# A change to a kernel

A Trainium2 kernel in raw Bass. Each change is traced through the code before it is run; then its result is given, and at the end why.

## The inputs

From the reference program:

~~~python
D_MODEL = 1024
BATCH = 1
SEQ = 1024
DEPTH = 1
N_META = 16
MIX_WIDTH = D_MODEL
MIX_A = MIX_WIDTH // 2
MIX_B = MIX_WIDTH - MIX_A
N_POOL_GROUPS = 4
POOL_GROUP_DIM = MIX_A // N_POOL_GROUPS
POOL_WINDOWS = (2, 4, 8, 16)
N_CONV_HEADS = 8
CONV_WIDTH = 3
MIX_IN = MIX_A + 3 * MIX_B
N_PEER_HEADS = 8
N_KEYS = 128
N_EXPERTS = N_KEYS * N_KEYS
D_QUERY = 256
D_QUERY_HALF = D_QUERY // 2
PEER_TOPK = 16
TOKEN_BLOCK = 128
EPS = 1e-6
kernel_name = "hymba_pool_shortconv_peer_layer"
_drawn_inputs = setup_inputs
def setup_inputs(seed: int = 0) -> dict:
    key = jax.random.key(seed)
    ks = jax.random.split(key, 16)
    f32 = jnp.float32
    nrm = lambda k, shape, scale: jax.random.normal(k, shape, f32) * scale
    gain = lambda k, shape: 1.0 + 0.02 * jax.random.normal(k, shape, f32)
    return {
        "x": jax.random.normal(ks[0], (BATCH, SEQ, D_MODEL), f32),
        "meta_tokens": nrm(ks[1], (N_META, D_MODEL), 1.0),
        "norm_mix_g": gain(ks[2], (DEPTH, D_MODEL)),
        "w_in": nrm(ks[3], (DEPTH, D_MODEL, MIX_IN), D_MODEL ** -0.5),
        "pool_w": nrm(ks[4], (DEPTH, N_POOL_GROUPS, POOL_GROUP_DIM, POOL_GROUP_DIM), POOL_GROUP_DIM ** -0.5),
        "pool_scale": 1.0 + 0.1 * jax.random.normal(ks[5], (DEPTH, MIX_A), f32),
        "conv_w": nrm(ks[6], (DEPTH, CONV_WIDTH, MIX_B), CONV_WIDTH ** -0.5),
        "norm_a_g": gain(ks[7], (DEPTH, MIX_A)),
        "norm_b_g": gain(ks[8], (DEPTH, MIX_B)),
        "w_out": nrm(ks[9], (DEPTH, MIX_WIDTH, D_MODEL), MIX_WIDTH ** -0.5),
        "norm_ffn_g": gain(ks[10], (DEPTH, D_MODEL)),
        "w_query": nrm(ks[11], (DEPTH, D_MODEL, N_PEER_HEADS * D_QUERY), D_MODEL ** -0.5),
        "sub_keys": nrm(ks[12], (DEPTH, N_PEER_HEADS, 2, N_KEYS, D_QUERY_HALF), D_QUERY_HALF ** -0.5),
        "expert_u": nrm(ks[13], (DEPTH, N_EXPERTS, D_MODEL), D_MODEL ** -0.5),
        "expert_v": nrm(ks[14], (DEPTH, N_EXPERTS, D_MODEL), 0.5),
        "norm_final_g": gain(ks[15], (D_MODEL,)),
    }
def setup_inputs(seed=0):
    import zlib
    import numpy as np
    out = dict(_drawn_inputs(seed))
    spreads = {}
    factors = {'meta_tokens': 2.734,
     'norm_a_g': 30.076,
     'norm_b_g': 31.472,
     'norm_final_g': 23.553,
     'norm_ffn_g': 16.868}
    for name, (base, spread) in spreads.items():
        noise = np.random.default_rng([zlib.crc32(name.encode()), seed]).standard_normal(out[name].shape)
        drawn = base * np.exp(spread * noise) if base else spread * noise
        out[name] = __import__('jax').numpy.asarray(drawn.astype(out[name].dtype))
    for name, factor in factors.items():
        out[name] = (out[name] * factor).astype(out[name].dtype)
    return out
~~~

## The kernel

This version passes the check below. Parts that the changes do not touch are left out, as marked.

~~~python
import concourse.bass as bass
from concourse import mybir
from concourse.alu_op_type import AluOpType as ALU
from contextlib import ExitStack
import numpy as np
FP32 = mybir.dt.float32
U32 = mybir.dt.uint32
BF16 = mybir.dt.bfloat16
ACT = mybir.ActivationFunctionType
AX = mybir.AxisListType
P = 128
D = 1024
KD = D // P
SEQ, META = 1024, 16
GW = 256
GT = GW // P
GRPS = SEQ // GW
COLS = GW + META
TILES = SEQ // P
NG = 4
HEADS, KEYS, TOPK = 8, 128, 16
HP = 2 * HEADS
HK = HEADS * TOPK
EPS = 1e-6
LOWEST = -3.0e38
BASE = (512, 0, 256, 768)
DENSE_TILES = 4
DT = DENSE_TILES * P
GATHERED = TILES - DENSE_TILES
DENSE_GROUP = {1: 0, 2: 1}
GATHERED_RANK = {0: 0, 1: 1, 6: 2, 7: 3}
SCATTER_RANK = 2
DENSE_RANK = {3: 0, 4: 1, 5: 2}
TABLED = len(DENSE_RANK)
SUB = 2 * P
WSLOTS = 4
RING = 8
PAIRS = 4
CAND = 64
HOTS = 8
HOTBUFS = 3
BATCHES = TABLED * P // HOTS
CHUNK = 32
STAGES = 2
CHUNKS = DT // CHUNK
FIRST_CHUNK = P // CHUNK
TABLE_CHUNKS = CHUNKS - FIRST_CHUNK
ZEROED = 4
GJ = 4
HALF_GROUPS = KEYS // GJ
VJ = 8
GROUPS = KEYS // VJ
SUMS = 2 * DENSE_TILES
USLOTS = 4
GSLOTS = VJ + 2
EARLY = GSLOTS
BETWEEN = 6
AFTER_BATCH = [8 * x + 5 for x in range(BETWEEN)]
FILL = (("conv0", 4.0), ("conv1", 4.0), ("conv2", 4.0), ("conv3", 4.0), ("gate", 4.0), ("y", 6.0), ("outp", 20.0), ("query", 66.0))
HOT_FILL = 1.0
DENSE_SPEED = 1.03
FIRST_FILL = 22.0
def program(nc, hT, x_rows, w_all, sub_keys, pool_w, small, rows_g, expert_u, expert_v, uT, out):
    h2_d = nc.dram_tensor("h2_scratch", (TILES, P, D), FP32, kind="Internal").ap()
    xf_d = nc.dram_tensor("xf_scratch", (TILES, P, D), FP32, kind="Internal").ap()
    xfT_d = nc.dram_tensor("xfT_scratch", (P, KD, DT), FP32, kind="Internal").ap()
    g_d = nc.dram_tensor("gate_tables", (HALF_GROUPS, P, CHUNKS, GJ * CHUNK), FP32, kind="Internal").ap()
    v_rows = expert_v.rearrange("(i j) d -> i (j d)", j=KEYS)
    steps = [("sumsq", 0, 0)] + [("pa", 0, i) for i in range(4)]
    for n in range(GRPS):
        more = n + 1 < GRPS
        steps += [("bcv", n, i) for i in range(4)]
        steps += [("sumsq", n + 1, 0)] if more else []
        steps += [("bcv", n, i) for i in range(4, 6)]
        steps += [("pool", n, 0)] + ([("pa", n + 1, 0)] if more else [])
        steps += [("ynorm", n, 0)] + ([("pa", n + 1, 1)] if more else [])
        steps += [("outp", n, t) for t in range(GT)]
        steps += [("pa", n + 1, i) for i in (2, 3)] if more else []
        steps += [("turn", n, t) for t in range(GT)]
        steps += [("query", n, i) for i in range(4)] + [("score", n, i) for i in range(2 * GT)]
    position = {s: i for i, s in enumerate(steps)}
    evictor = ["dve" if s[0] == "outp" else "act" for s in steps]
    emptied_count = [evictor[:i + 1].count(e) for i, e in enumerate(evictor)]
    uses, freed = [], 0
    for kind, n, i in steps:
        if kind == "pa" and i % 2 == 1:
            uses.append((i // 2, "step", position[kind, n, i] + 1))
        elif kind == "bcv":
            uses.append((2 + i, "step", position[kind, n, i] + 1))
        elif kind == "outp" and i == 0:
            for s in range(3):
                freed += 1
                uses.append((8 + s, "freed", freed))
            uses.append((11, "step", position["outp", n, GT - 1] + 1))
        elif kind == "query":
            freed += 1
            uses.append((12 + 2 * i, "freed", freed))
# ... lines 98 to 103 left out
    ROWS = [("u", 0), ("u", 1), ("v", 0), ("u", 2), ("v", 1), ("u", 3), ("v", 2), ("v", 3)]
    first_row = {s: HK * i for i, s in enumerate(ROWS)}
    LAST_ROW = HK * len(ROWS)
    ctx = ExitStack()
    with ctx:
        def sb(name, shape, dt=FP32):
            return ctx.enter_context(nc.sbuf_tensor(name, shape, dt))
        def sem(name):
            return ctx.enter_context(nc.semaphore(name))
        ARENA = 34528
        arena = sb("arena", [P, ARENA])
        def at(offset, *shape):
            n = int(np.prod(shape))
            assert offset + n <= ARENA, (offset, shape)
            v = arena[:, offset:offset + n]
            return v.rearrange("p (a b) -> p a b", a=shape[0]) if len(shape) == 2 else v
# ... lines 120 to 122 left out
        SQ = 12288 + 2 * KD * COLS
        sq, h2b = at(SQ, KD, COLS), at(SQ, GT, D)
        PROJ = SQ + KD * COLS
        projb = at(PROJ, 12, COLS)
        xt = [at(PROJ + 8 * COLS, D), at(PROJ + 20 * COLS, D)]
        abuf = [at(PROJ + 12 * COLS + 4 * COLS * i, 4, COLS) for i in range(2)]
        REST = PROJ + 20 * COLS + D
        yT = at(REST, KD, GW)
        tA, tB = at(REST + 2048, COLS), at(REST + 2048 + COLS, COLS)
        REST += 2048 + 2 * COLS
        std = at(REST, 2 * GW)
        xfb = at(REST + 512, GT, D)
        squared = at(REST + 2560, D // 2).bitcast(BF16)
# ... lines 136 to 154 left out
        ident = sb("ident", [P, P])
# ... lines 156 to 168 left out
        gate = sb("gate", [P, HK])
# ... lines 170 to 173 left out
        dots = sb("dots", [P, 2, HK])
        gsum = sb("gsum", [P, 2, GATHERED * HEADS])
        col = sb("col", [P, 16])
        smalls = sb("smalls", [P, 32])
        psum = ctx.enter_context(nc.psum_tensor("pairs", [P, PAIRS, 1024], FP32))
        bank = [psum[:, n // 2, (n % 2) * 512:(n % 2 + 1) * 512] for n in range(8)]
        s_bank, o_bank, g_bank = bank[0:4], bank[4:8], bank[0:4]
        score_bank = [o_bank[x % 4] if x < EARLY else s_bank[x % 4] for x in range(KEYS)]
        g_mix, pscale = smalls[:, 0:8], smalls[:, 8:12]
        convw = smalls[:, 12:24].rearrange("p (w c) -> p w c", w=3)
        g_ab = smalls[:, 24:32]
        eps = col[:, 0:1]
# ... lines 186 to 190 left out
        w_freed = sem("w_freed")
        xT_loaded = [sem(f"xT_loaded{i}") for i in range(2)]
        xt_loaded = [sem(f"xt_loaded{i}") for i in range(GT)]
        x_squared = sem("x_squared")
        squares = sem("squares")
        pe_step = sem("pe_step")
        act_emptied = sem("act_emptied")
        dve_emptied = sem("dve_emptied")
        emptied = {"act": act_emptied, "dve": dve_emptied}
        std_ready = sem("std_ready")
        xn_ready = sem("xn_ready")
        pooled = sem("pooled")
        conv_done = sem("conv_done")
        y_ready = sem("y_ready")
        xf_ready = sem("xf_ready")
        kept = [sem(f"kept{i}") for i in range(GT)]
        xfT_kept = sem("xfT_kept")
        keyed = sem("keyed")
# ... lines 209 to 220 left out
        s_shifted = sem("s_shifted")
        s_exped = sem("s_exped")
# ... lines 223 to 248 left out
        def full(step):
            return position[step] + 1
        def empty(step):
            return emptied_count[position[step]]
        def of_tile(d, t):
            return d[t, :, :]
        g_flat = g_d.rearrange("g p c n -> (g p c n)").unsqueeze(1)
        zeros = junk[:].rearrange("p a b -> p (a b)").bitcast(FP32)[:, 0:FIRST_CHUNK * GJ * CHUNK]
        LAST_STEP = len(steps)
        ACT_STEPS = evictor.count("act")
        COST = {"keys": 6.8, "cands": 1.4, "pairs": 6.2, "digits": 3.4, "pick": 3.9, "keep": 1.5, "spread": 1.5, "row": 1.35}
        def ranking_of(r):
            return ([("keys", r, q) for q in range(4)] + [("cands", r, 0)] + [("pairs", r, q) for q in range(2)]
                    + [("digits", r, 0)] + [("pick", r, q) for q in range(4)] + [("keep", r, 0)])
# ... lines 263 to 282 left out
        QUERY_US = 14.2
        exp_after = None
        for n in range(GRPS):
# ... lines 286 to 290 left out
            for where, us in FILL:
                plan[n, where] = take(us)
                if ("keep", SCATTER_RANK, 0) in plan[n, where]:
                    i = plan[n, where].index(("keep", SCATTER_RANK, 0))
                    ranked_at = sum(COST[u[0]] for u in plan[n, where][:i + 1])
                    late_by = int((ranked_at + 2.0) / QUERY_US)
                    exp_after = {"conv0": ("bcv", n, 1), "conv1": ("bcv", n, 2), "conv2": ("bcv", n, 3), "conv3": ("bcv", n, 4),
                                 "gate": ("bcv", n, 5), "y": ("bcv", n, 5), "outp": ("ynorm", n, 0),
                                 "query": ("query", n, min(late_by, 3))}[where]
        assert not to_rank
        scatter_to = rows
# ... lines 302 to 323 left out
        items = [("gate", a, 0) if kind == "tile" else ("sum", a, n) for kind, a, n in dense]
# ... lines 325 to 344 left out
        for kind, a, b in order:
# ... lines 346 to 364 left out
            def load_x(n):
                if n >= 2:
                    sp.wait_ge(pe_step, full(("query", n - 2, 3)))
                    if n - 2 in DENSE_GROUP:
                        sp.wait_ge(xfT_kept, 16 * (DENSE_GROUP[n - 2] + 1))
                sp.dma_start(xnT[n % 2], hT[:, :, BASE[n]:BASE[n] + COLS]).then_inc(xT_loaded[n % 2], 16)
            loads = [0]
            def load_w():
                k = loads[0]
                loads[0] += 1
                if k >= WSLOTS:
                    _, by, count = uses[k - WSLOTS]
                    sp.wait_ge(pe_step if by == "step" else w_freed, count)
                sp.dma_start(wslot[k % WSLOTS].rearrange("p k n -> p (k n)"), w_all[uses[k][0], :, :]).then_inc(w_loaded[k % WSLOTS], 16)
# ... lines 379 to 395 left out
            def load_u(x):
                if x >= USLOTS:
                    sp.wait_ge(s_full, x - USLOTS + 1)
                sp.dma_start(uslot[:, x % USLOTS, :], uT[x, :, :]).then_inc(u_in[x % USLOTS], 16)
            def load_v(g, j):
                if g > 0:
                    sp.wait_ge(o_full, g * SUMS)
                x = g * VJ + j
                sp.dma_start(vrows[:, j, :], v_rows[:, x * D:(x + 1) * D]).then_inc(v_in[j], 16)
            def load_gates(h):
                if h >= 2:
                    sp.wait_ge(w_ready, GJ * (h - 2) + GJ)
                sp.dma_start(gtab[h % 2].rearrange("p c j t -> p c (j t)"), g_d[h, :, :, :]).then_inc(g_in[h % 2], 16)
# ... lines 409 to 458 left out
            def scatter(h):
                if h == 0:
                    pool.wait_ge(zeroed, 16 * ZEROED)
                    pool.wait_ge(s_gates, 1)
                else:
                    pool.wait_ge(scattered, 16 * TOPK * h)
                for k in range(h * TOPK, (h + 1) * TOPK):
                    nc.gpsimd.indirect_dma_start(out=g_flat, out_offset=bass.IndirectOffsetOnAxis(ap=place[:, k:k + 1], axis=0),
                                                 in_=gate[:, k:k + 1], in_offset=None, compute_op=ALU.add).then_inc(scattered, 16)
            def load_xf(t):
                pool.wait_ge(kept[t % GT], 32 * (1 if t < GT else GRPS))
                if t >= 2:
                    pool.wait_ge(rows_used, first_row["u", t - 2] + HK)
                pool.dma_start(xf[:, t % 2, :], of_tile(xf_d, DENSE_TILES + t)).then_inc(xf_in[t % 2], 16)
# ... lines 473 to 492 left out
        def _(pe):
# ... lines 494 to 496 left out
            def next_w():
                k = used[0]
                used[0] += 1
                pe.wait_ge(w_loaded[k % WSLOTS], 16 * (k // WSLOTS) + 16)
                return wslot[k % WSLOTS]
            def chunk(out_, w, c, xn):
                for k in range(KD):
                    last = nc.tensor.matmul(out_, w[:, k, c * P:(c + 1) * P], xn[:, k, :], start=(k == 0), stop=(k == KD - 1))
                return last
            for s, (kind, n, i) in enumerate(steps):
# ... lines 507 to 523 left out
                elif kind == "pool":
                    if n == 0:
                        pe.wait_ge(const_in, 64)
                    for g in range(NG):
                        pe.wait_ge(pooled, n * NG + g + 1)
                        last = nc.tensor.matmul(pair[:, g * GW:(g + 1) * GW], poolw[:, g, :], yT[:, g, :], start=True, stop=True)
                elif kind == "ynorm":
                    pe.wait_ge(squares, n + 1)
                    for c in range(2):
                        for k in range(NG):
                            last = nc.tensor.matmul(pair[:, c * GW:(c + 1) * GW], ones[:], sq[:, c * NG + k, 0:GW],
                                                    start=(k == 0), stop=(k == NG - 1))
                elif kind == "outp" and i == 0:
                    pe.wait_ge(emptied[evictor[s + 1 - PAIRS]], emptied_count[s + 1 - PAIRS])
                    both = [pair, psum[:, (s + 1) % PAIRS, :]]
                    for q in range(4):
                        w = next_w()
                        for t in range(GT):
                            for k in range(KD):
                                if q == 0 and t == 0:
                                    pe.wait_ge(y_ready, KD * n + k + 1)
                                last = nc.tensor.matmul(both[t][:, q * SUB:(q + 1) * SUB], yT[:, k, t * P:(t + 1) * P], w[:, k, :],
                                                        start=(k == 0), stop=(k == KD - 1))
                            if q == 3 and t == 0:
                                last.then_inc(pe_step, 1)
                        if q < 3:
                            last.then_inc(w_freed, 1)
                    last.then_inc(pe_step, 1)
                    continue
                elif kind == "outp":
                    continue
                elif kind == "turn":
                    pe.wait_ge(xf_ready, n * GT + i + 1)
                    for k in range(KD):
                        last = nc.tensor.transpose(pair[:, k * P:(k + 1) * P], xfb[:, i, k * P:(k + 1) * P], ident[:])
                elif kind == "query":
                    if i == 0:
                        pe.wait_ge(act_emptied, empty(("turn", n, GT - 1)))
                    for c in range(4):
                        if c % 2 == 0:
                            w = next_w()
                        last = chunk(pair[:, c * GW:(c + 1) * GW], w, c % 2, xnT[n % 2][:, :, 0:GW])
                        if c == 1:
                            last.then_inc(w_freed, 1)
                elif kind == "score":
                    if i == 0:
                        pe.wait_ge(act_emptied, empty(("query", n, 3)))
                    t, m = i // 2, i % 2
                    for c in range(HEADS):
# ... lines 573 to 582 left out
            def score_tile(x):
                pe.wait_ge(u_in[x % USLOTS], 16 * (x // USLOTS) + 16)
                if x >= 4:
                    pe.wait_ge(act_ready, x - 3)
                for k in range(KD):
                    last = nc.tensor.matmul(score_bank[x], uslot[:, x % USLOTS, k * P:(k + 1) * P], xfT[:, k, :],
                                            start=(k == 0), stop=(k == KD - 1))
                last.then_inc(s_full, 1)
# ... lines 591 to 611 left out
            for kind, a, n in dense:
# ... lines 613 to 615 left out
                else:
# ... lines 617 to 621 left out
                    for j in range(VJ):
                        x = g * VJ + j
                        if n == 0:
                            pe.wait_ge(v_in[j], 16 * g + 16)
                            pe.wait_ge(w_ready, x + 1)
                        last = nc.tensor.matmul(o_bank[n % 4], gated[:, x % GSLOTS, t * P:(t + 1) * P], vrows[:, j, half * 512:(half + 1) * 512],
                                                start=(j == 0), stop=(j == VJ - 1))
                    last.then_inc(o_full, 1)
        @block.scalar
        def _(act):
            act.wait_ge(const_dve, 3)
            def square_x(n):
                act.wait_ge(xT_loaded[n % 2], 16 * (n // 2) + 16)
                if n >= 2:
                    for t in range(GT):
                        act.wait_ge(kept[t], 32 * (n - 1))
                nc.scalar.activation(sq, xnT[n % 2], ACT.Square).then_inc(x_squared, 1)
            def load_xt(n, t):
                if t == 0:
                    act.wait_ge(conv_done, NG * n + NG)
                elif n > 0:
                    act.wait_ge(dve_emptied, GT * n)
                act.dma_start(xt[t], of_tile(x_rows, BASE[n] // P + t)).then_inc(xt_loaded[t], 16)
            square_x(0)
            act.wait_ge(small_in, 16)
            for kind, n, i in steps:
                if kind == "outp":
                    if i == 0:
                        for t in range(GT):
                            act.wait_ge(dve_emptied, GT * n + t + 1)
                            nc.scalar.activation(squared, h2b[:, t, :], ACT.Square, accum_out=col[:, 1 + t:2 + t])
                            act.drain()
                            nc.scalar.activation(col[:, 5 + t:6 + t], col[:, 1 + t:2 + t], ACT.Sqrt, bias=eps, scale=1.0 / D).then_inc(std_ready, 1)
                    continue
                if kind == "bcv" and i == 2 and n + 1 < GRPS:
                    square_x(n + 1)
                if kind == "turn":
                    act.wait_ge(xf_ready, GT * n + i + 1)
                    tile = BASE[n] // P + i
                    act.dma_start(of_tile(h2_d, tile), h2b[:, i, :]).then_inc(kept[i], 16)
                    act.dma_start(of_tile(xf_d, tile), xfb[:, i, :]).then_inc(kept[i], 16)
                if kind == "query" and i == 0:
                    act.wait_ge(y_ready, KD * n + KD)
                if kind == "score" and n > 0:
                    act.wait_ge(keyed, 4 * (GT * (n - 1) + i // 2) + 4)
                act.wait_ge(pe_step, full((kind, n, i)))
                pair = psum[:, position[kind, n, i] % PAIRS, :]
                halves = pair.rearrange("p (c t) -> p c t", c=2)[:, :, 0:COLS]
                if kind == "sumsq":
                    if n > 1:
                        act.wait_ge(y_ready, KD * (n - 1))
                    nc.scalar.activation(std[:, 0:COLS], pair[:, 0:COLS], ACT.Sqrt, bias=eps, scale=1.0 / D).then_inc(act_emptied, 1)
                elif kind == "pa":
                    nc.scalar.activation(abuf[n % 2][:, i, :], pair[:, 0:COLS], ACT.Copy).then_inc(act_emptied, 1)
                elif kind == "bcv":
                    nc.scalar.activation(projb[:, 2 * i:2 * i + 2, :], halves, ACT.Copy).then_inc(act_emptied, 1)
                elif kind == "pool":
                    for g in range(NG):
                        last = nc.scalar.activation(abuf[n % 2][:, g, 0:GW], pair[:, g * GW:(g + 1) * GW], ACT.Copy, scale=pscale[:, g:g + 1])
                    last.then_inc(act_emptied, 1)
                    act.drain()
                    if n > 0:
                        for t in range(GT):
                            act.wait_ge(kept[t], 32 * n)
                    nc.scalar.activation(sq[:, 0:NG, 0:GW], abuf[n % 2][:, :, 0:GW], ACT.Square)
                    act.wait_ge(conv_done, NG * n + NG)
                    nc.scalar.activation(sq[:, NG:KD, 0:GW], projb[:, 1:8:2, 0:GW], ACT.Square).then_inc(squares, 1)
                    for t in range(GT):
                        load_xt(n, t)
                elif kind == "ynorm":
                    if n + 1 < GRPS:
                        act.wait_ge(xn_ready, KD * (n + 2))
                    nc.scalar.activation(std, pair[:, 0:2 * GW], ACT.Sqrt, bias=eps, scale=1.0 / (NG * P)).then_inc(act_emptied, 1)
                elif kind == "turn":
                    nc.scalar.activation(xnT[n % 2][:, :, i * P:(i + 1) * P], pair.rearrange("p (k t) -> p k t", k=KD), ACT.Copy).then_inc(act_emptied, 1)
                    if i == GT - 1 and n in DENSE_GROUP:
                        act.wait_ge(act_emptied, empty((kind, n, i)))
                        c = DENSE_GROUP[n] * GW
                        act.dma_start(xfT_d[:, :, c:c + GW], xnT[n % 2][:, :, 0:GW]).then_inc(xfT_kept, 16)
                elif kind == "query":
                    to = projb[:, 4 * i:4 * i + 4, 0:GW] if i < 3 else abuf[n % 2][:, :, 0:GW]
                    nc.scalar.activation(to, pair.rearrange("p (c t) -> p c t", c=4), ACT.Copy).then_inc(act_emptied, 1)
                elif kind == "score":
                    nc.scalar.activation(scores[i // 2][:, (i % 2) * D:(i % 2 + 1) * D], pair, ACT.Copy).then_inc(act_emptied, 1)
                if (kind, n, i) == exp_after:
                    act.wait_ge(s_shifted, 1)
                    nc.scalar.activation(gate[:], gate[:], ACT.Exp).then_inc(s_exped, 1)
                if kind == "bcv" and n == 0 and i < ZEROED:
                    g = HALF_GROUPS // ZEROED
                    act.wait_ge(zero_ready, 1)
                    act.dma_start(g_d[i * g:(i + 1) * g, :, 0:FIRST_CHUNK, :].rearrange("g p c n -> p g (c n)"),
                                  zeros.unsqueeze(1).to_broadcast([P, g, FIRST_CHUNK * GJ * CHUNK])).then_inc(zeroed, 16)
            act.wait_ge(d_shifted, 1)
            nc.scalar.activation(route[:, 2, :, :], route[:, 2, :, :], ACT.Exp).then_inc(d_exped, 1)
            act.wait_ge(xfT_kept, 16 * len(DENSE_GROUP))
            for t in range(GT):
                act.wait_ge(kept[t], 32 * GRPS)
            for t in range(TABLED):
                act.wait_ge(turned, t + 1)
                nc.scalar.activation(routeT[:, :, t * P:(t + 1) * P], bank[4 + t][:, 0:3 * P].rearrange("p (m k) -> p m k", m=3), ACT.Copy).then_inc(turned_out, 1)
            act.drain()
            def first_hots(b):
                c = b % HOTBUFS
                if b >= HOTBUFS:
                    act.wait_ge(table_full, 2 * (b - HOTBUFS) + 2)
                for t in range(HOTS):
                    nc.scalar.activation(hots[:, c, 0, t, :], iota[:], ACT.Square, scale=-1.0, bias=routeT[:, 0, b * HOTS + t:b * HOTS + t + 1])
                act.drain()
                nc.scalar.activation(hots[:, c, 0], hots[:, c, 0], ACT.Relu, scale=-4.0, bias=ones[:, 0:1]).then_inc(hot_first, 1)
            def gelu_tile(x):
                if x >= GSLOTS:
                    act.wait_ge(o_full, SUMS * ((x - GSLOTS) // VJ + 1))
                act.wait_ge(s_full, x + 1)
                nc.scalar.activation(gated[:, x % GSLOTS, :], score_bank[x], ACT.Gelu).then_inc(act_ready, 1)
# ... lines 736 to 777 left out
        def _(dve):
# ... lines 779 to 781 left out
            def act_has(kind, n, i):
                dve.wait_ge(act_emptied, empty((kind, n, i)))
# ... lines 784 to 803 left out
            def candidates():
                sums_of = cand[:].rearrange("p (h c) -> p h c", c=CAND)
                both = tops[:].rearrange("p (h s) k -> p h s k", s=2)
                one, two = both[:, :, 0, :], both[:, :, 1, :]
                for start, a, na, nb in ((0, 0, 1, 16), (16, 1, 3, 8), (40, 4, 4, 4), (56, 8, 8, 1)):
                    shape = [P, HEADS, na, nb]
                    nc.vector.tensor_tensor(sums_of[:, :, start:start + na * nb].rearrange("p h (a b) -> p h a b", a=na),
                                            one[:, :, a:a + na].unsqueeze(3).to_broadcast(shape),
                                            two[:, :, 0:nb].unsqueeze(2).to_broadcast(shape), ALU.add)
                dve.drain()
# ... lines 814 to 852 left out
            def pick(q):
                hot = scratch[:].rearrange("p (h k a) -> p h k a", h=4, k=TOPK)
                nc.vector.tensor_tensor(hot, digit[:, 2 * q:2 * q + 2].rearrange("p h s k -> p (h s) k").unsqueeze(3).to_broadcast([P, 4, TOPK, TOPK]),
                                        iota[:, 0:TOPK].unsqueeze(1).unsqueeze(1).to_broadcast([P, 4, TOPK, TOPK]), ALU.is_equal)
                dve.drain()
                nc.vector.tensor_tensor(hot, hot, topi[:, 4 * q:4 * q + 4, :].unsqueeze(2).to_broadcast([P, 4, TOPK, TOPK]), ALU.mult)
                dve.drain()
                nc.vector.tensor_reduce(half_i[:, :, 2 * q * TOPK:(2 * q + 2) * TOPK].rearrange("p s (h k) -> p h s k", h=2),
                                        hot.rearrange("p (h s) k a -> p h s k a", s=2), AX.X, ALU.add)
                dve.drain()
# ... lines 863 to 913 left out
            def normalise(e, groups):
                nc.vector.tensor_reduce(gsum[:, 0, 0:groups], e, AX.X, ALU.add)
                dve.drain()
                nc.vector.reciprocal(gsum[:, 1, 0:groups], gsum[:, 0, 0:groups])
                dve.drain()
                return nc.vector.tensor_tensor(e, e, gsum[:, 1, 0:groups].unsqueeze(2).to_broadcast([P, groups, TOPK]), ALU.mult)
# ... lines 920 to 972 left out
            def fill(n, where):
                for u in plan[n, where]:
                    unit(*u)
            def norm_x(n):
                act_has("sumsq", n, 0)
                r = std[:, 0:COLS]
                nc.vector.reciprocal(r, r)
                dve.drain()
                for k in range(KD):
                    nc.vector.scalar_tensor_tensor(out=xnT[n % 2][:, k, :], in0=xnT[n % 2][:, k, :], scalar=g_mix[:, k:k + 1],
                                                   in1=r, op0=ALU.mult, op1=ALU.mult).then_inc(xn_ready, 1)
            def pool_windows(n):
                for g in range(NG):
# ... lines 986 to 994 left out
                    nc.vector.scalar_tensor_tensor(out=yT[:, g, :], in0=src[:, META:COLS], scalar=1.0 / width,
                                                   in1=a[:, META:COLS], op0=ALU.mult, op1=ALU.subtract).then_inc(pooled, 1)
                    dve.drain()
            def conv(n, g):
# ... lines 999 to 1010 left out
            def conv_gate(n, g):
                act_has("bcv", n, 4 + g // 2)
                v = projb[:, 2 * g + 1, 0:GW]
                nc.vector.tensor_tensor(v, v, projb[:, 8 + g, META:COLS], ALU.mult).then_inc(conv_done, 1)
            def norm_y(n):
                act_has("ynorm", n, 0)
                nc.vector.reciprocal(std, std)
                dve.drain()
                for k in range(KD):
                    src = abuf[n % 2][:, k, 0:GW] if k < NG else projb[:, 2 * (k - NG) + 1, 0:GW]
                    r = std[:, 0:GW] if k < NG else std[:, GW:2 * GW]
                    nc.vector.scalar_tensor_tensor(out=yT[:, k, :], in0=src, scalar=g_ab[:, k:k + 1], in1=r,
                                                   op0=ALU.mult, op1=ALU.mult).then_inc(y_ready, 1)
            def residual(n, t):
                dve.wait_ge(pe_step, full(("outp", n, t)))
                dve.wait_ge(xt_loaded[t], 16 * n + 16)
                nc.vector.tensor_tensor(h2b[:, t, :], psum[:, position["outp", n, t] % PAIRS, :], xt[t], ALU.add).then_inc(dve_emptied, 1)
            def norm_h(n, t):
                dve.wait_ge(std_ready, GT * n + t + 1)
                nc.vector.reciprocal(col[:, 11 + t:12 + t], col[:, 5 + t:6 + t])
                dve.drain()
                if n > 0:
                    dve.wait_ge(kept[t], 32 * n)
                    dve.wait_ge(pe_step, full(("turn", n - 1, t)))
                nc.vector.scalar_tensor_tensor(out=xfb[:, t, :], in0=h2b[:, t, :], scalar=col[:, 11 + t:12 + t],
                                               in1=g_ffn, op0=ALU.mult, op1=ALU.mult).then_inc(xf_ready, 1)
            dve.wait_ge(small_in, 16)
            norm_x(0)
            dve.wait_ge(const_pool, 3)
            nc.vector.tensor_scalar(token_u[:, 1:2], token_u[:, 0:1], 5, None, ALU.logical_shift_right)
            dve.drain()
            nc.vector.scalar_tensor_tensor(out=token[:], in0=token_u[:, 1:2], scalar=float((GJ - 1) * CHUNK), in1=token_u[:, 0:1],
                                           op0=ALU.mult, op1=ALU.add)
            for n in range(GRPS):
# ... lines 1045 to 1055 left out
                conv_gate(n, 2)
                conv_gate(n, 3)
                fill(n, "y")
                norm_y(n)
                fill(n, "outp")
                residual(n, 0)
                residual(n, 1)
                norm_h(n, 0)
                norm_h(n, 1)
                fill(n, "query")
            dve.wait_ge(d_exped, 1)
            normalise(route[:, 2, :, :].rearrange("p t (h k) -> p (t h) k", h=HEADS), TABLED * HEADS).then_inc(d_gates, 1)
            dve.wait_ge(act_emptied, ACT_STEPS)
            dve.wait_ge(xfT_kept, 16 * len(DENSE_GROUP))
            for t in range(GT):
                dve.wait_ge(kept[t], 32 * GRPS)
            for b in range(BATCHES):
                c = b % HOTBUFS
# ... lines 1074 to 1087 left out
def kernel(x, meta_tokens, norm_mix_g, w_in, pool_w, pool_scale, conv_w, norm_a_g, norm_b_g, w_out, norm_ffn_g,
# ... lines 1089 to 1092 left out
    tiles_first = lambda w: np.ascontiguousarray(w.reshape(KD, P, -1).transpose(1, 0, 2))
    per_partition = lambda v: v.reshape(-1, P).T
    pieces = lambda w: tiles_first(w).reshape(P, KD, -1, SUB).transpose(2, 0, 1, 3).reshape(-1, P, KD * SUB)
# ... lines 1096 to 1100 left out
    rows_g = np.concatenate([a(norm_ffn_g)[0], a(norm_final_g)])[None, :].repeat(P, axis=0)
    chunks = [0, 1, 2, 3, 8, 12, 9, 13, 10, 14, 11, 15, 4, 5, 6, 7]
    w_in_by_use = a(w_in)[0].reshape(D, 16, P)[:, chunks, :].reshape(D, 16 * P)
    arrays = {
        "hT": tiles_first(h.T),
        "x": x2.reshape(TILES, P, D),
        "w_all": np.concatenate([pieces(w_in_by_use), pieces(a(w_out)[0]), pieces(a(w_query)[0])], axis=0),
        "sub_keys": a(sub_keys)[0].transpose(3, 0, 1, 2).reshape(P, HP * KEYS),
        "pool_w": a(pool_w)[0].transpose(1, 0, 2).reshape(P, NG * P),
        "small": small,
# ... lines 1111 to 1117 left out
    args = [nc.dram_tensor(n, v.shape, mybir.dt.from_np(v.dtype), kind="ExternalInput").ap() for n, v in arrays.items()]
    result = nc.dram_tensor("out", (TILES, P, D), FP32, kind="ExternalOutput").ap()
# ... lines 1120 to 1123 left out
~~~

## The check

Each version is built for the chip and then run in the instruction-level simulator with its race detector on. The run must end, and the outputs must be finite and agree with the reference within bounds. A version can fail by a data race, a semaphore race, a deadlock, NaN or inf, wrong values, a read of memory that it has not written, or a refusal by the build. The simulator fills memory that was never written with NaN and refuses most reads of bytes that still belong to an earlier tile.

## Change 1, to the kernel above

~~~diff
--- before.py
+++ after.py
@@ -56,7 +56,7 @@
 EARLY = GSLOTS
 BETWEEN = 6
 AFTER_BATCH = [8 * x + 5 for x in range(BETWEEN)]
-FILL = (("conv0", 4.0), ("conv1", 4.0), ("conv2", 4.0), ("conv3", 4.0), ("gate", 4.0), ("y", 6.0), ("outp", 20.0), ("query", 66.0))
+FILL = (("conv0", 4.0), ("conv1", 4.0), ("conv2", 4.0), ("conv3", 4.0), ("gate", 4.0), ("y", 15.0), ("outp", 10.0), ("query", 68.0))
 HOT_FILL = 1.0
 DENSE_SPEED = 1.03
 FIRST_FILL = 22.0
@@ -72,14 +72,13 @@
         steps += [("bcv", n, i) for i in range(4)]
         steps += [("sumsq", n + 1, 0)] if more else []
         steps += [("bcv", n, i) for i in range(4, 6)]
-        steps += [("pool", n, 0)] + ([("pa", n + 1, 0)] if more else [])
-        steps += [("ynorm", n, 0)] + ([("pa", n + 1, 1)] if more else [])
-        steps += [("outp", n, t) for t in range(GT)]
-        steps += [("pa", n + 1, i) for i in (2, 3)] if more else []
+        steps += [("pool", n, 0)] + [("outp", n, t) for t in range(GT)]
+        steps += [("ynorm", n, 0)] + [("outp", n, GT + t) for t in range(GT)]
+        steps += [("pa", n + 1, i) for i in range(4)] if more else []
         steps += [("turn", n, t) for t in range(GT)]
         steps += [("query", n, i) for i in range(4)] + [("score", n, i) for i in range(2 * GT)]
     position = {s: i for i, s in enumerate(steps)}
-    evictor = ["dve" if s[0] == "outp" else "act" for s in steps]
+    evictor = [{"outp": "dve", "ynorm": "roots"}.get(s[0], "act") for s in steps]
     emptied_count = [evictor[:i + 1].count(e) for i, e in enumerate(evictor)]
     uses, freed = [], 0
     for kind, n, i in steps:
@@ -87,11 +86,8 @@
             uses.append((i // 2, "step", position[kind, n, i] + 1))
         elif kind == "bcv":
             uses.append((2 + i, "step", position[kind, n, i] + 1))
-        elif kind == "outp" and i == 0:
-            for s in range(3):
-                freed += 1
-                uses.append((8 + s, "freed", freed))
-            uses.append((11, "step", position["outp", n, GT - 1] + 1))
+        elif kind == "outp" and i % GT == GT - 1:
+            uses += [(8 + 2 * (i // GT) + s, "step", position[kind, n, i] + 1) for s in range(2)]
         elif kind == "query":
             freed += 1
             uses.append((12 + 2 * i, "freed", freed))
@@ -174,6 +170,8 @@
         dots = sb("dots", [P, 2, HK])
         gsum = sb("gsum", [P, 2, GATHERED * HEADS])
         col = sb("col", [P, 16])
+        ycol = sb("ycol", [P, 3, 2 * GT])
+        g_pool = sb("g_pool", [P, NG])
         smalls = sb("smalls", [P, 32])
         psum = ctx.enter_context(nc.psum_tensor("pairs", [P, PAIRS, 1024], FP32))
         bank = [psum[:, n // 2, (n % 2) * 512:(n % 2 + 1) * 512] for n in range(8)]
@@ -196,12 +194,15 @@
         pe_step = sem("pe_step")
         act_emptied = sem("act_emptied")
         dve_emptied = sem("dve_emptied")
-        emptied = {"act": act_emptied, "dve": dve_emptied}
+        g_pool_ready = sem("g_pool_ready")
+        y_summed = sem("y_summed")
+        emptied = {"act": act_emptied, "dve": dve_emptied, "roots": y_summed}
         std_ready = sem("std_ready")
         xn_ready = sem("xn_ready")
         pooled = sem("pooled")
         conv_done = sem("conv_done")
         y_ready = sem("y_ready")
+        y_root = sem("y_root")
         xf_ready = sem("xf_ready")
         kept = [sem(f"kept{i}") for i in range(GT)]
         xfT_kept = sem("xfT_kept")
@@ -295,7 +296,7 @@
                     ranked_at = sum(COST[u[0]] for u in plan[n, where][:i + 1])
                     late_by = int((ranked_at + 2.0) / QUERY_US)
                     exp_after = {"conv0": ("bcv", n, 1), "conv1": ("bcv", n, 2), "conv2": ("bcv", n, 3), "conv3": ("bcv", n, 4),
-                                 "gate": ("bcv", n, 5), "y": ("bcv", n, 5), "outp": ("ynorm", n, 0),
+                                 "gate": ("bcv", n, 5), "y": ("pool", n, 0), "outp": ("outp", n, GT),
                                  "query": ("query", n, min(late_by, 3))}[where]
         assert not to_rank
         scatter_to = rows
@@ -533,25 +534,17 @@
                         for k in range(NG):
                             last = nc.tensor.matmul(pair[:, c * GW:(c + 1) * GW], ones[:], sq[:, c * NG + k, 0:GW],
                                                     start=(k == 0), stop=(k == NG - 1))
-                elif kind == "outp" and i == 0:
-                    pe.wait_ge(emptied[evictor[s + 1 - PAIRS]], emptied_count[s + 1 - PAIRS])
-                    both = [pair, psum[:, (s + 1) % PAIRS, :]]
-                    for q in range(4):
-                        w = next_w()
-                        for t in range(GT):
-                            for k in range(KD):
-                                if q == 0 and t == 0:
-                                    pe.wait_ge(y_ready, KD * n + k + 1)
-                                last = nc.tensor.matmul(both[t][:, q * SUB:(q + 1) * SUB], yT[:, k, t * P:(t + 1) * P], w[:, k, :],
-                                                        start=(k == 0), stop=(k == KD - 1))
-                            if q == 3 and t == 0:
-                                last.then_inc(pe_step, 1)
-                        if q < 3:
-                            last.then_inc(w_freed, 1)
-                    last.then_inc(pe_step, 1)
-                    continue
                 elif kind == "outp":
-                    continue
+                    half, t = i // GT, i % GT
+                    if t == 0:
+                        w_out = [next_w(), next_w()]
+                    for q in range(2):
+                        for k in range(NG):
+                            if t == 0 and q == 0:
+                                pe.wait_ge(y_ready, KD * n + NG * half + k + 1)
+                            last = nc.tensor.matmul(pair[:, q * 512:(q + 1) * 512], yT[:, NG * (1 - half) + k, t * P:(t + 1) * P],
+                                                    w_out[q].rearrange("p k n -> p (k n)")[:, k * 512:(k + 1) * 512],
+                                                    start=(k == 0), stop=(k == NG - 1))
                 elif kind == "turn":
                     pe.wait_ge(xf_ready, n * GT + i + 1)
                     for k in range(KD):
@@ -640,18 +633,27 @@
                 if t == 0:
                     act.wait_ge(conv_done, NG * n + NG)
                 elif n > 0:
-                    act.wait_ge(dve_emptied, GT * n)
+                    act.wait_ge(dve_emptied, empty(("outp", n - 1, GT - 1)))
                 act.dma_start(xt[t], of_tile(x_rows, BASE[n] // P + t)).then_inc(xt_loaded[t], 16)
+            def spread_after(step):
+                if step == exp_after:
+                    act.wait_ge(s_shifted, 1)
+                    nc.scalar.activation(gate[:], gate[:], ACT.Exp).then_inc(s_exped, 1)
             square_x(0)
             act.wait_ge(small_in, 16)
             for kind, n, i in steps:
                 if kind == "outp":
-                    if i == 0:
-                        for t in range(GT):
-                            act.wait_ge(dve_emptied, GT * n + t + 1)
-                            nc.scalar.activation(squared, h2b[:, t, :], ACT.Square, accum_out=col[:, 1 + t:2 + t])
-                            act.drain()
-                            nc.scalar.activation(col[:, 5 + t:6 + t], col[:, 1 + t:2 + t], ACT.Sqrt, bias=eps, scale=1.0 / D).then_inc(std_ready, 1)
+                    if i >= GT:
+                        t = i - GT
+                        act.wait_ge(dve_emptied, empty((kind, n, i)))
+                        nc.scalar.activation(squared, h2b[:, t, :], ACT.Square, accum_out=col[:, 1 + t:2 + t])
+                        act.drain()
+                        nc.scalar.activation(col[:, 5 + t:6 + t], col[:, 1 + t:2 + t], ACT.Sqrt, bias=eps, scale=1.0 / D).then_inc(std_ready, 1)
+                    spread_after((kind, n, i))
+                    continue
+                if kind == "ynorm":
+                    act.wait_ge(y_summed, n + 1)
+                    nc.scalar.activation(ycol[:, 1, :], ycol[:, 0, :], ACT.Sqrt, bias=eps, scale=1.0 / (NG * P)).then_inc(y_root, 1)
                     continue
                 if kind == "bcv" and i == 2 and n + 1 < GRPS:
                     square_x(n + 1)
@@ -660,16 +662,23 @@
                     tile = BASE[n] // P + i
                     act.dma_start(of_tile(h2_d, tile), h2b[:, i, :]).then_inc(kept[i], 16)
                     act.dma_start(of_tile(xf_d, tile), xfb[:, i, :]).then_inc(kept[i], 16)
-                if kind == "query" and i == 0:
-                    act.wait_ge(y_ready, KD * n + KD)
                 if kind == "score" and n > 0:
                     act.wait_ge(keyed, 4 * (GT * (n - 1) + i // 2) + 4)
+                if kind == "pool":
+                    if n == 0:
+                        act.wait_ge(g_pool_ready, 1)
+                    else:
+                        for t in range(GT):
+                            act.wait_ge(kept[t], 32 * n)
+                    for g in range(NG):
+                        act.wait_ge(conv_done, NG * n + g + 1)
+                        nc.scalar.activation(yT[:, NG + g, :], projb[:, 2 * g + 1, 0:GW], ACT.Copy, scale=g_ab[:, NG + g:NG + g + 1]).then_inc(y_ready, 1)
                 act.wait_ge(pe_step, full((kind, n, i)))
                 pair = psum[:, position[kind, n, i] % PAIRS, :]
                 halves = pair.rearrange("p (c t) -> p c t", c=2)[:, :, 0:COLS]
                 if kind == "sumsq":
-                    if n > 1:
-                        act.wait_ge(y_ready, KD * (n - 1))
+                    if n > 0:
+                        act.wait_ge(xn_ready, KD * n)
                     nc.scalar.activation(std[:, 0:COLS], pair[:, 0:COLS], ACT.Sqrt, bias=eps, scale=1.0 / D).then_inc(act_emptied, 1)
                 elif kind == "pa":
                     nc.scalar.activation(abuf[n % 2][:, i, :], pair[:, 0:COLS], ACT.Copy).then_inc(act_emptied, 1)
@@ -677,21 +686,13 @@
                     nc.scalar.activation(projb[:, 2 * i:2 * i + 2, :], halves, ACT.Copy).then_inc(act_emptied, 1)
                 elif kind == "pool":
                     for g in range(NG):
-                        last = nc.scalar.activation(abuf[n % 2][:, g, 0:GW], pair[:, g * GW:(g + 1) * GW], ACT.Copy, scale=pscale[:, g:g + 1])
+                        nc.scalar.activation(yT[:, g, :], pair[:, g * GW:(g + 1) * GW], ACT.Copy, scale=g_pool[:, g:g + 1]).then_inc(y_ready, 1)
+                    for g in range(NG):
+                        last = nc.scalar.activation(sq[:, g, 0:GW], pair[:, g * GW:(g + 1) * GW], ACT.Square, scale=pscale[:, g:g + 1])
                     last.then_inc(act_emptied, 1)
-                    act.drain()
-                    if n > 0:
-                        for t in range(GT):
-                            act.wait_ge(kept[t], 32 * n)
-                    nc.scalar.activation(sq[:, 0:NG, 0:GW], abuf[n % 2][:, :, 0:GW], ACT.Square)
-                    act.wait_ge(conv_done, NG * n + NG)
                     nc.scalar.activation(sq[:, NG:KD, 0:GW], projb[:, 1:8:2, 0:GW], ACT.Square).then_inc(squares, 1)
                     for t in range(GT):
                         load_xt(n, t)
-                elif kind == "ynorm":
-                    if n + 1 < GRPS:
-                        act.wait_ge(xn_ready, KD * (n + 2))
-                    nc.scalar.activation(std, pair[:, 0:2 * GW], ACT.Sqrt, bias=eps, scale=1.0 / (NG * P)).then_inc(act_emptied, 1)
                 elif kind == "turn":
                     nc.scalar.activation(xnT[n % 2][:, :, i * P:(i + 1) * P], pair.rearrange("p (k t) -> p k t", k=KD), ACT.Copy).then_inc(act_emptied, 1)
                     if i == GT - 1 and n in DENSE_GROUP:
@@ -703,9 +704,7 @@
                     nc.scalar.activation(to, pair.rearrange("p (c t) -> p c t", c=4), ACT.Copy).then_inc(act_emptied, 1)
                 elif kind == "score":
                     nc.scalar.activation(scores[i // 2][:, (i % 2) * D:(i % 2 + 1) * D], pair, ACT.Copy).then_inc(act_emptied, 1)
-                if (kind, n, i) == exp_after:
-                    act.wait_ge(s_shifted, 1)
-                    nc.scalar.activation(gate[:], gate[:], ACT.Exp).then_inc(s_exped, 1)
+                spread_after((kind, n, i))
                 if kind == "bcv" and n == 0 and i < ZEROED:
                     g = HALF_GROUPS // ZEROED
                     act.wait_ge(zero_ready, 1)
@@ -1012,19 +1011,29 @@
                 act_has("bcv", n, 4 + g // 2)
                 v = projb[:, 2 * g + 1, 0:GW]
                 nc.vector.tensor_tensor(v, v, projb[:, 8 + g, META:COLS], ALU.mult).then_inc(conv_done, 1)
-            def norm_y(n):
-                act_has("ynorm", n, 0)
-                nc.vector.reciprocal(std, std)
-                dve.drain()
-                for k in range(KD):
-                    src = abuf[n % 2][:, k, 0:GW] if k < NG else projb[:, 2 * (k - NG) + 1, 0:GW]
-                    r = std[:, 0:GW] if k < NG else std[:, GW:2 * GW]
-                    nc.vector.scalar_tensor_tensor(out=yT[:, k, :], in0=src, scalar=g_ab[:, k:k + 1], in1=r,
-                                                   op0=ALU.mult, op1=ALU.mult).then_inc(y_ready, 1)
-            def residual(n, t):
-                dve.wait_ge(pe_step, full(("outp", n, t)))
-                dve.wait_ge(xt_loaded[t], 16 * n + 16)
-                nc.vector.tensor_tensor(h2b[:, t, :], psum[:, position["outp", n, t] % PAIRS, :], xt[t], ALU.add).then_inc(dve_emptied, 1)
+            def roots_y(n):
+                step = ("ynorm", n, 0)
+                pair = psum[:, position[step] % PAIRS, :]
+                dve.wait_ge(pe_step, full(step))
+                for i in range(2 * GT):
+                    over = tA[:, 0:2 * P] if i < GT else tB[:, 0:2 * P]
+                    last = nc.vector.tensor_tensor_reduce(out=over[:, i % GT * P:(i % GT + 1) * P], in0=pair[:, i * P:(i + 1) * P], in1=ident[:],
+                                                          scale=1.0, scalar=0.0, op0=ALU.mult, op1=ALU.add, accum_out=ycol[:, 0, i:i + 1])
+                last.then_inc(y_summed, 1)
+            def add_half(n, i):
+                half, t = i // GT, i % GT
+                dve.wait_ge(pe_step, full(("outp", n, i)))
+                if i == 0:
+                    dve.wait_ge(y_root, n + 1)
+                    nc.vector.reciprocal(ycol[:, 2, :], ycol[:, 1, :])
+                    dve.drain()
+                if half == 0:
+                    dve.wait_ge(xt_loaded[t], 16 * n + 16)
+                elif t == 0:
+                    dve.drain()
+                r = ycol[:, 2, GT * (1 - half) + t:GT * (1 - half) + t + 1]
+                nc.vector.scalar_tensor_tensor(out=h2b[:, t, :], in0=psum[:, position["outp", n, i] % PAIRS, :], scalar=r,
+                                               in1=xt[t] if half == 0 else h2b[:, t, :], op0=ALU.mult, op1=ALU.add).then_inc(dve_emptied, 1)
             def norm_h(n, t):
                 dve.wait_ge(std_ready, GT * n + t + 1)
                 nc.vector.reciprocal(col[:, 11 + t:12 + t], col[:, 5 + t:6 + t])
@@ -1035,6 +1044,7 @@
                 nc.vector.scalar_tensor_tensor(out=xfb[:, t, :], in0=h2b[:, t, :], scalar=col[:, 11 + t:12 + t],
                                                in1=g_ffn, op0=ALU.mult, op1=ALU.mult).then_inc(xf_ready, 1)
             dve.wait_ge(small_in, 16)
+            nc.vector.tensor_tensor(g_pool[:], pscale, g_ab[:, 0:NG], ALU.mult).then_inc(g_pool_ready, 1)
             norm_x(0)
             dve.wait_ge(const_pool, 3)
             nc.vector.tensor_scalar(token_u[:, 1:2], token_u[:, 0:1], 5, None, ALU.logical_shift_right)
@@ -1056,10 +1066,12 @@
                 conv_gate(n, 2)
                 conv_gate(n, 3)
                 fill(n, "y")
-                norm_y(n)
+                roots_y(n)
+                add_half(n, 0)
+                add_half(n, 1)
                 fill(n, "outp")
-                residual(n, 0)
-                residual(n, 1)
+                add_half(n, GT)
+                add_half(n, GT + 1)
                 norm_h(n, 0)
                 norm_h(n, 1)
                 fill(n, "query")
@@ -1101,10 +1113,12 @@
     rows_g = np.concatenate([a(norm_ffn_g)[0], a(norm_final_g)])[None, :].repeat(P, axis=0)
     chunks = [0, 1, 2, 3, 8, 12, 9, 13, 10, 14, 11, 15, 4, 5, 6, 7]
     w_in_by_use = a(w_in)[0].reshape(D, 16, P)[:, chunks, :].reshape(D, 16 * P)
+    halves = tiles_first(a(w_out)[0]).reshape(P, 2, NG, 2, 512)[:, ::-1]
+    w_out_pieces = halves.transpose(1, 3, 0, 2, 4).reshape(4, P, KD * SUB)
     arrays = {
         "hT": tiles_first(h.T),
         "x": x2.reshape(TILES, P, D),
-        "w_all": np.concatenate([pieces(w_in_by_use), pieces(a(w_out)[0]), pieces(a(w_query)[0])], axis=0),
+        "w_all": np.concatenate([pieces(w_in_by_use), w_out_pieces, pieces(a(w_query)[0])], axis=0),
         "sub_keys": a(sub_keys)[0].transpose(3, 0, 1, 2).reshape(P, HP * KEYS),
         "pool_w": a(pool_w)[0].transpose(1, 0, 2).reshape(P, NG * P),
         "small": small,
~~~

### Trace

1. Hunks in order.
- FILL: "y" 6 to 15, "outp" 20 to 10, "query" 66 to 68.
- `steps`: pool, outp 0,1, ynorm, outp 2,3, then pa(n+1) 0..3. `evictor` gains "roots" for ynorm.
- `uses`: w_out pieces 8,9 after outp 1 and 10,11 after outp 3, all by step; `w_freed` is counted for query only.
- New `ycol` [P,3,4], `g_pool` [P,4]; new semaphores `g_pool_ready`, `y_summed`, `y_root`.
- `exp_after` targets for "y" and "outp".
- PE outp: K split into halves, yT 4..7 then 0..3, 512-column outputs.
- ACT: `load_xt` count, outp, ynorm, pool, sumsq and query waits.
- DVE: `roots_y`, `add_half` replace `norm_y`, `residual`; `g_pool` is computed.
- Host: `w_out_pieces`.

2. Are weight layout and order right? `reshape(P, 2, NG, 2, 512)[:, ::-1]` puts k-tiles 4..7 first; `transpose(1, 3, 0, 2, 4)` gives piece 2*half+q, with 4*512 = 2048 = KD*SUB per partition. PE reads `w_out[q]...[:, k*512:(k+1)*512]` against `yT[:, NG * (1 - half) + k]`: half 0 uses tiles 4..7 with pieces 8,9. Consumption order is 8,9,10,11,0,1,12,13, which is the order of `uses`. With four slots, piece 0 replaces 8 (outp 1 done), 1 replaces 9, 12 replaces 10 (outp 3 done). `w_freed` now rises once per query, and `freed` counts the same. Counts per group stay 20 (18 for the last, which has no pa steps after it).

3. Do PSUM pairs recycle safely? Four steps before each, with a following group: pool from bcv3, outp0 from sumsq(n+1), outp1 from bcv4, ynorm from bcv5, outp2 from pool, outp3 from outp0, pa0 from outp1, pa1 from ynorm, pa2 from outp2, pa3 from outp3. Each has an evictor that increments once: ACT for its kinds, `add_half` on `dve_emptied`, `roots_y` on `y_summed`. The generic wait at the loop head is left out (507 on); the map `emptied` has all three keys. For group 3, without sumsq or pa, the same count lists apply. The pool pair is read by four Copies and four Squares, and only the last Square increments `act_emptied`, so outp2 cannot write under a reader. Outp and ynorm outputs each fit one 2 KiB bank per matmul. In ynorm the second accumulation starts after the first has ended, so the bit clearing that the Trainium skill's PSUM page describes harms nothing.

4. Is the normalisation algebra the same? Pool half: `yT = pair * g_pool` with `g_pool = pscale * g_ab[0:4]`; its square is `(pair * pscale)^2`. Conv half: `projb * g_ab[4+g]`, square of `projb`. ynorm replicates token sums over partitions, with columns i = c*2+t in blocks of 128. Multiplying by `ident` and adding along the free axis leaves token p's sum on partition p in `ycol[:, 0, i]`. Sqrt uses 1/(4*128) and eps as before. `r` for half 0 takes index 2+t (conv), for half 1 index t (pool). These agree. The value is x + r_conv*conv_part + r_pool*pool_part.

5. `y_ready`: ACT increments four times for conv, then four for pool. PE waits 8n+4*half+k+1: n=0 gives 1..4 then 5..8; n=3 gives 25..32. Only ACT increments. Is yT overwritten early? DVE's pool windows write yT 0..3 for group n after `add_half(n-1, 3)` waited for outp 3. ACT writes 4..7 after its outp step n-1 waited for `dve_emptied`, itself after outp 3. ACT writes 0..3 after `pe_step` for pool. Closed.

6. `h2b` and `sq` share offset SQ. Suspicion: `add_half(n, 0)` writes `h2b` while PE ynorm still reads `sq`, since outp0 precedes ynorm. `roots_y` runs first with `dve.wait_ge(pe_step, full(step))`, and `add_half` also waits `y_root`; the read has ended. In the other direction, ACT writes `sq` in group n after `act.wait_ge(kept[t], 32 * n)`, now moved ahead of the conv Copies, and `square_x` keeps its own kept wait. PE's sumsq(n+1) read of `sq` precedes pool, and ACT has evicted it.

7. Removed waits. `sumsq` waited for `norm_y` readers of `std`; `std` now serves only sumsq, whose last reader is norm_x(n-1), covered by `xn_ready >= KD*n`: n=1 needs 8, n=3 needs 24. The ynorm `xn_ready` wait guarded the same `std`. Query's `y_ready` wait guarded DVE's reads of projb and abuf. The scaled conv reads now belong to ACT, and PE waits for their `y_ready` and `squares` before the query steps whose `pe_step` ACT awaits; DVE's conv reads precede `conv_done`, which ACT awaits. DVE's abuf reads precede `pooled`, then PE pool, then ACT.

8. xt[0] lies over projb chunks 8..11; ACT refills these in bcv n+1 only after waiting for `add_half` 2 and 3, which follow the read in `add_half` 0. `load_xt` t=1 waits `empty(("outp", n-1, 1))`, the last read of xt[1]. For t=0, `conv_done` comes after that read in DVE order.

9. DVE hazards. Half 0: `reciprocal` then drain before `r` is read. Half 1: drain at t=0, covering both `h2b` tiles. `ycol[:,0]` is rewritten only after `y_root` of the earlier group; `ycol[:,1]` only after the next `y_summed`. The in0 operand is PSUM and in1 SBUF, so at most one PSUM tensor. `ident` has no kernel argument, so it is built on chip; its writer is left out. DVE has `const_pool` 3 and its own order before the first use; the printed lines show no gap. `smalls` is covered by `small_in`, `g_pool` by `g_pool_ready`.

10. Can it deadlock? PE: outp0 needs conv `y_ready`, which ACT gives before waiting for pool; ynorm needs `squares`, from ACT after pool. DVE: `roots_y`, then `add_half` 0,1 waiting for `y_root`; ACT's skip over outp 0,1 waits for nothing. outp3 needs `add_half` 0, which needs only ynorm and outp0. ACT then waits for `add_half` 2, 3 and gives `std_ready`; norm_h and turn follow. No cycle.

11. Exp placement: for "outp" ACT waits for `add_half(n,2)`, behind `fill(n,"outp")`. A later unit in that fill waiting on `s_exped` would hang. Does `keep` of rank 2 land there? One rank costs 27.2+1.4+12.4+3.4+15.6+1.5 = 61.5. Group 1's ranks should run in group 2, where slots before "query" sum to 45, but whole units can overrun a slot, so `keep` may fall in "outp" or in "query". `take` and `unit` are left out, so this is an estimate. Totals go from 112 to 113, which does not worsen the `keyed` wait or `assert not to_rank` in total, though granularity is unseen.

12. Two small tiles add 64 bytes per partition. The riskiest access is the `h2b` write over `sq`, closed by `dve.wait_ge(pe_step, full(step))` in `roots_y`. Remaining risk lies in the fill plan and in unseen waits. The forecast is a pass.

Verdict before the run: it passes the check (chance of passing: 82 in 100).

### Result

The version passed the check. It also gave the right result on a Trainium2 chip.

## Why change 1 passed

A near version deadlocked:

~~~text
DeadlockException: Deadlock detected!
simulate(): machine quiescent with 9 timeline(s) still parked — deadlock:
  Core 0: ACT waits for DVE, DVE waits for ACT.
  Core 0: ACT is stuck at I-10328 (Activation, kernel.py:655): dve_emptied (Sem117) is 1 and must be >= 3. DVE I-11663 (TensorScalarPtr, kernel.py:1034) would add 1, but comes 2 instructions after I-11660, where DVE is stuck; 18 more instructions would add to it.
  Core 0: DVE is stuck at I-11660 (Reciprocal, kernel.py:1027): y_root (Sem124) is 0 and must be >= 1. ACT I-10328 (Activation, kernel.py:655) would add 1, but ACT is stuck at it; 3 more instructions would add to it.
[cut]
~~~

From that version to this one:

~~~diff
--- before.py
+++ after.py
@@ -79,5 +79,5 @@
         steps += [("query", n, i) for i in range(4)] + [("score", n, i) for i in range(2 * GT)]
     position = {s: i for i, s in enumerate(steps)}
-    evictor = ["dve" if s[0] in ("outp", "ynorm") else "act" for s in steps]
+    evictor = [{"outp": "dve", "ynorm": "roots"}.get(s[0], "act") for s in steps]
     emptied_count = [evictor[:i + 1].count(e) for i, e in enumerate(evictor)]
     uses, freed = [], 0
@@ -196,5 +196,6 @@
         dve_emptied = sem("dve_emptied")
         g_pool_ready = sem("g_pool_ready")
-        emptied = {"act": act_emptied, "dve": dve_emptied}
+        y_summed = sem("y_summed")
+        emptied = {"act": act_emptied, "dve": dve_emptied, "roots": y_summed}
         std_ready = sem("std_ready")
         xn_ready = sem("xn_ready")
@@ -652,5 +653,5 @@
                     continue
                 if kind == "ynorm":
-                    act.wait_ge(dve_emptied, empty((kind, n, i)))
+                    act.wait_ge(y_summed, n + 1)
                     nc.scalar.activation(ycol[:, 1, :], ycol[:, 0, :], ACT.Sqrt, bias=eps, scale=1.0 / (NG * P)).then_inc(y_root, 1)
                     continue
@@ -1019,5 +1020,5 @@
                     last = nc.vector.tensor_tensor_reduce(out=over[:, i % GT * P:(i % GT + 1) * P], in0=pair[:, i * P:(i + 1) * P], in1=ident[:],
                                                           scale=1.0, scalar=0.0, op0=ALU.mult, op1=ALU.add, accum_out=ycol[:, 0, i:i + 1])
-                last.then_inc(dve_emptied, 1)
+                last.then_inc(y_summed, 1)
             def add_half(n, i):
                 half, t = i // GT, i % GT
~~~

The easiest place to break was the count that ACT waits for at ynorm. `steps` places ynorm after the first two outp steps, but DVE runs `roots_y(n)` before `add_half(n, 0)` and `add_half(n, 1)`. `emptied_count` counts in step order, so a semaphore shared by those kinds promises an order that DVE does not follow.

In the near version ynorm was counted as "dve", and `empty(("ynorm", 0, 0))` came to 3: two outp steps and itself. `roots_y` had added 1. The message shows it: `dve_emptied` "is 1 and must be >= 3", with ACT stuck at I-10328. DVE sat at the Reciprocal I-11660, where `y_root` "is 0 and must be >= 1"; I-10328 itself would add that 1. The missing additions come from the two `add_half` calls behind I-11660, which closes the cycle.

Here ynorm's evictor is "roots", `last.then_inc(y_summed, 1)` feeds a semaphore of its own, and `act.wait_ge(y_summed, n + 1)` counts `roots_y` alone. `dve_emptied` then counts only outp, whose four additions per group follow step order. The rule comes from the code and the message: a step-order count on one semaphore is reachable only if the incrementing engine does not wait, before its last increment within that count, for something that the waiter gives only behind its own wait.

The trace in hindsight. The forecast was right. Step 10 decided it, with step 3's "`roots_y` on `y_summed`"; neither compared DVE's order with the step order behind `emptied_count`, the point on which the near version failed. Step 10 is false in "needs only ynorm and outp0": `add_half(n, 0)` also waits for `y_root` and `xt_loaded[t]`. Step 8 is false in "ACT refills these in bcv n+1": query 2 of the same group first writes projb chunks 8 to 11. ACT has already waited for the later `add_half` calls there, so the conclusion stands. Step 11 leaves open where `keep` falls, with `take` and `unit` left out, and step 9's `ident` writer is not printed; the pass shows only that neither did harm in this run.

To carry over. When steps of two kinds share a completion semaphore whose wait values come from a step list, compare that list with the incrementing engine's program order, and check that no increment within the count waits for something that the waiter gives only behind that wait.
